# A change to a kernel

A Trainium2 kernel in raw Bass. Each change is traced through the code before it is run; then its result is given, and at the end why.

## The inputs

From the reference program:

~~~python
D_MODEL = 1024
BATCH = 1
SEQ = 512
DEPTH = 1
CHUNK = 64
QBLK = 128
A_QBLK = CHUNK
HEAD_DIM = 64
A_HEADS = 8
A_DIM = A_HEADS * HEAD_DIM
IDX_HEADS = 8
IDX_DIM = 64
TOPK_MAX = 256
B_HEADS = 8
B_DIM = B_HEADS * HEAD_DIM
C_HEADS = 4
C_HEAD_DIM = 128
C_DIM = C_HEADS * C_HEAD_DIM
N_MEM = 256
N_BRANCH = 3
D_FF = ((8 * D_MODEL // 3 + 255) // 256) * 256
REL_BUCKETS = 32
REL_MAX_DIST = 128
EPS = 1e-6
SPLIT_SIZES = (A_DIM, A_DIM, A_DIM, IDX_HEADS * IDX_DIM, IDX_DIM, IDX_HEADS,
               B_DIM, B_DIM, B_DIM, C_DIM, N_BRANCH * D_MODEL)
N_IN = sum(SPLIT_SIZES)
DEPTH_2 = 2
N_A = DEPTH_2 // 2
N_B = DEPTH_2 - N_A
PLE_DIM = 256
ROPE_THETA = 10000.0
A_HEADS_2 = 4
A_DQK = 128
A_DV = 256
A_QK = A_HEADS_2 * A_DQK
A_VW = A_HEADS_2 * A_DV
A_CONV = 4
A_CHUNK = 64
A_COLS = 2 * A_QK + 3 * A_VW + 2 * A_HEADS_2
B_KV_HEADS = 4
B_HD = 128
DILATED_GROUPS = ((128, 1), (512, 4), (2048, 16))
B_GROUPS = len(DILATED_GROUPS)
B_QW = B_GROUPS * B_KV_HEADS * B_HD
def setup_inputs(seed=0):
    out = dict(first_inputs(seed))
    for name, value in second_inputs(seed + 1).items():
        if name != "x":
            out[name + "_2"] = value
    return out
def setup_inputs(seed=0):
    import zlib
    import numpy as np
    out = dict(_drawn_inputs(seed))
    spreads = {}
    factors = {'b_gate': 8.0,
     'g_mem': 8.0,
     'g_mix_post': 3.319,
     'g_ffn_pre': 3.147,
     'g_ffn_post': 4.719,
     'hnorm_a_2': 3.598,
     'norm_kv_2': 8.0,
     'knorm_2': 8.0,
     'norm_b_2': 8.0,
     'qnorm_b_2': 8.0,
     'ple_norm_2': 7.307}
    for name, (base, spread) in spreads.items():
        noise = np.random.default_rng([zlib.crc32(name.encode()), seed]).standard_normal(out[name].shape)
        drawn = base * np.exp(spread * noise) if base else spread * noise
        out[name] = __import__('jax').numpy.asarray(drawn.astype(out[name].dtype))
    for name, factor in factors.items():
        out[name] = (out[name] * factor).astype(out[name].dtype)
    return out
~~~

## The kernel

This version passes the check below. Parts that the changes do not touch are left out, as marked.

~~~python
from contextlib import ExitStack
import math
import numpy as np
import concourse.bass as bass
from concourse import mybir
F32 = mybir.dt.float32
F32R = mybir.dt.float32r
ALU = mybir.AluOpType
ACT = mybir.ActivationFunctionType
AX_X = mybir.AxisListType.X
ds = bass.ds
P = 128
S = 512
# ... lines 14 to 74 left out
ROW_AT = [0, 128, 384, 768]
def constants():
    p, f = np.arange(P)[:, None], np.arange(P)[None, :]
    sq = np.zeros((P, len(SQ), P), np.float32)
    sq[:, SQ["ident"]] = p == f
    sq[:, SQ["ntri"]] = -1.0 * (p >= f)
    sq[:, SQ["nones"]] = -1.0
    sq[:, SQ["bmask"]] = p < f
    sq[:, SQ["mmask"]] = np.where(p <= f, 0.0, NEG)
    sq[:, SQ["adm"]] = np.where((p < 64) & (f >= 64), FILL, 0.0)
    rel = (np.arange(SPAN) - 511).astype(np.int32)
    n = np.abs(rel)
    ratio = np.log(np.maximum(n, 1).astype(np.float32) / np.float32(8)) / np.float32(math.log(16)) * np.float32(8)
    large = np.minimum(8 + ratio.astype(np.float32).astype(np.int32), 15)
    bucket = np.where(rel > 0, 16, 0) + np.where(n < 8, n, large)
    onehot = (np.arange(BUCKETS)[:, None] == bucket[None, ::-1]).astype(np.float32)
    inv = np.float32(10000.0) ** (-np.arange(0, 128, 2, dtype=np.float32) / np.float32(128))
    ang = np.arange(S, dtype=np.float32)[:, None] * inv[None, :]
    rope = np.stack([np.cos(ang), np.sin(ang)], 1).astype(np.float32)
    q, k = p, np.arange(4 * P)[None, :] - 3 * P
    dil = np.zeros((P, 256 + 512 + 512), np.float32)
    dist = q - k
    dil[:, 0:256] = np.where((dist >= 0) & (dist <= 128), 0.0, NEG)[:, 256:]
    for i, r in ((0, 4), (1, 16)):
        dil[:, 256 + 512 * i:768 + 512 * i] = np.where((dist >= 0) & (dist % r == 0), 0.0, NEG)
    pick = np.zeros((4, 4, P), np.float32)
    for h in range(4):
        pick[h, h] = 1.0
    return {"c_sq": sq.reshape(P, -1), "c_onehot": onehot, "c_rope": rope, "c_dil": dil,
            "c_pick": pick.reshape(4, -1)}
def head_and_tile(n):
    return 2 * (n // 8) + n % 2, n % 8 // 2
N_VEC = 12
LAG_T, LAG_OUT = 3, 4
BESIDE_C = [("iq", 0, 0, 5), ("iq", 1, 5, 8), ("aqk", 0, 13, 7)]
BESIDE_A = [("bqk", s, 8 * s, 8) for s in range(4)]
SCORE_STEPS = [6, 7, 8, 9, 10, 11, 14, 15, 16, 17, 18, 19]
IK_W = 72
def in_step(beside, step):
    return [(stage, s, b, k) for stage, s, first, steps in beside for b in range(2) for k in range(KD)
            if first + (KD * b + k) * steps // (2 * KD) == step]
def slabs_begun(beside, step):
    return [p[:2] for p in in_step(beside, step - 1) if p[2:] == (0, 0)]
def slabs_finished(beside, step):
    return [p[:2] for p in in_step(beside, step - 1) if p[2:] == (1, KD - 1)]
def score_pairs(step):
    return [(j, j // 3, 1 + j % 3) for j, at_step in enumerate(SCORE_STEPS) if at_step == step]
def score_bank(j):
    return 2 if j < 6 else 0
def word_of(u):
    return 4 * (u % 4)
def at(base, i, o, unroll=2):
    return base + o + unroll * i, (base + o) % 2, (base + o) // 2 + unroll // 2 * i
def over_slabs(eng, stage, body, first=0, count=None, unroll=2):
    n = COUNT[stage] - first if count is None else count
    full = n // unroll if n > unroll else 0
    if full:
        with eng.Fori(0, full) as i:
            for s in range(unroll):
                body(i, first + s, first + s + unroll * i)
    for s in range(full * unroll, n):
        body(0, first + s, first + s)
def build(nc, A):
    ctx = ExitStack()
    with ctx:
        _program(nc, A, ctx)
def _program(nc, A, ctx):
    SB0 = 16512
    ARENA = 115
    def place(name, kib, words, dtype=F32, parts=P):
        return nc.alloc_sbuf_tensor_at(name, [parts, words], dtype, offset=SB0 + int(kib * 1024))
    def arena(name, kib, words, dtype=F32, parts=P):
        return place(name, ARENA + kib, words, dtype, parts)
    def sem(name):
        return ctx.enter_context(nc.semaphore(name))
    resid = place("resid", 0, NT * D)
    R3 = resid[:].rearrange("p (t d) -> p t d", t=NT)
    raw = place("raw", 16, 2 * SLAB)
    w_hi = place("w_hi", 32, 2 * SLAB, F32R)
    w_lo = place("w_lo", 48, 2 * SLAB, F32R)
    h_hi = place("h_hi", 64, KD * S, F32R)
    h_lo = place("h_lo", 80, KD * S, F32R)
    sq = place("sq", 96, len(SQ) * P)
    dil = place("dil", 99.5, 1280)
    rope = place("rope", 104.5, NT * 128)
    pick = place("pick", 106.5, 4 * P)
    gain_row = place("gain_row", 108.5, D)
    col = place("col", 112.5, V_ROWS)
    SMALL = [113.0]
    def small(name, words):
        t = place(name, SMALL[0], words)
        SMALL[0] += -(-words * 4 // 32) * 32 / 1024
        assert SMALL[0] <= ARENA
        return t
    NN = len(NORMS)
    sumsq = small("sumsq", NN * NT * 4)
    meansq = small("meansq", NN * NT)
    rstd = small("rstd", NN * NT)
    half_neg = small("half_neg", 16)
    iw = small("iw", NT * 8)
    negmax = small("negmax", 16)
    total = small("total", 16)
    inverse = small("inverse", 16)
    gate_bias = small("gate_bias", 2)
    a_col = small("a_col", 16)
    em_col = small("em_col", 16)
    den = small("den", 16)
    den_inv = small("den_inv", 16)
    head_ss = small("head_ss", 16)
    head_ms = small("head_ms", 16)
    head_rs = small("head_rs", 16)
    top8 = small("top8", 24)
    def const(name):
        return sq[:, SQ[name] * P:(SQ[name] + 1) * P]
    ROW = NT * D
    junk = arena("junk", 88, D)
    xs = arena("xs", 0, ROW)
    xs_mem = arena("xs_mem", 40, 2 * D)
    mem_rows = arena("mem_rows", 32, 2 * D)
    vec_rows = arena("vec_rows", 48, P)
    memT_hi = arena("memT_hi", 72, KD * N_MEM, F32R)
    memT_lo = arena("memT_lo", 80, KD * N_MEM, F32R)
    cqT = arena("cqT", 0, 4 * S)
    yc_hi, yc_lo = arena("yc_hi", 0, 4 * S, F32R), arena("yc_lo", 8, 4 * S, F32R)
    mkT, mv = arena("mkT", 64, 4 * N_MEM), arena("mv", 68, 2 * HALF)
    iqT, ikT = arena("iqT", 16, 4 * S), arena("ikT", 24, S)
    relu = arena("relu", 74, 4 * S)
    iw_row = arena("iw_row", 26, S, parts=8)
    masks, work = arena("masks", 48, PACK), arena("work", 53, PACK)
    bqkT = arena("bqkT", 16, 8 * S)
    yb_hi, yb_lo = arena("yb_hi", 16, 4 * S, F32R), arena("yb_lo", 24, 4 * S, F32R)
    bv = arena("bv", 64, NT * HALF)
    stick_a = [arena(f"stick_a{n}", k, PACK) for n, k in enumerate((72, 82, 48, 53))]
    sp_raw, sp_hi, sp_lo = arena("sp_raw", 77, PACK), arena("sp_hi", 87, PACK, F32R), arena("sp_lo", 58, PACK, F32R)
    sums_r = place("sums_r", 103.5, 2 * P, F32R)
    aqkT = arena("aqkT", 32, 8 * S)
    ya_hi, ya_lo = arena("ya_hi", 32, 4 * S, F32R), arena("ya_lo", 40, 4 * S, F32R)
    av = arena("av", 58, NT * HALF)
    onehot = arena("onehot", 54, SPAN, parts=BUCKETS)
    rel_sb = arena("rel_sb", 57, 8, parts=BUCKETS)
    bias_row = arena("bias_row", 60, SPAN, parts=8)
    bias = arena("bias", 66, 8 * S)
    offset = [arena(f"offset{a}", 53 + 2 * a, S) for a in range(2)]
    prob = [arena(f"prob{a}", 82 + 2 * a, S) for a in range(4)]
    probT = [place(f"probT{a}", 99.5 + 2 * a, S) for a in range(2)]
    merged_hi, merged_lo = arena("merged_hi", 48, KD * S, F32R), arena("merged_lo", 64, KD * S, F32R)
    gate = [arena(f"gate{a}", 80 + 2 * a, S) for a in range(2)]
    term, summed = arena("term", 84, S), arena("summed", 86, S)
    rows_out = arena("rows_out", 0, ROW)
    f_hi, f_lo = arena("f_hi", 0, NF * S, F32R), arena("f_lo", 44, NF * S, F32R)
    ff_sig, ff_prod = arena("ff_sig", 88, S), arena("ff_prod", 90, S)
    y_hi, y_lo = [ya_hi, yb_hi, yc_hi], [ya_lo, yb_lo, yc_lo]
    qk2T = arena("qk2T", 0, KD * S)
    V1W = 257
    v1 = arena("v1", 16, NT * 4 * V1W)
    o2, z2 = arena("o2", 33, ROW), arena("z2", 49, ROW)
    conv = [arena(f"conv{a}", 65 + 2 * a, S) for a in range(2)]
    convsig = [arena(f"convsig{a}", 69 + 2 * a, S) for a in range(2)]
    decay = [arena("decay0", 65, PACK), place("decay1", 80, PACK)]
    wts = [arena("wts0", 70, PACK), place("wts1", 85, PACK)]
    rows4 = [arena(n, 75 + 2 * i, S, parts=4) for i, n in enumerate(["i_row", "f_row", "nf_row", "a_row", "m_row", "em_row"])]
    i_row, f_row, nf_row, a_row, m_row, em_row = rows4
    y2_hi, y2_lo = arena("y2_hi", 0, KD * S, F32R), arena("y2_lo", 65, KD * S, F32R)
    ple_proj, ple_gate = arena("ple_proj", 33, ROW), arena("ple_gate", 49, ROW)
    p_rows = place("p_rows", 64, NT * 256)
    pT_hi, pT_lo = place("pT_hi", 68, 2 * S, F32R), place("pT_lo", 72, 2 * S, F32R)
    hk_hi, hk_lo = arena("hk_hi", 0, KD * S, F32R), arena("hk_lo", 16, KD * S, F32R)
# ... lines 242 to 252 left out
    prob3T = [place(f"prob3T{a}", 80 + 2 * a, S) for a in range(2)]
    prob_y = place("prob_y", 84, S)
    y3_hi, y3_lo = place("y3_hi", 64, 4 * S, F32R), place("y3_lo", 72, 4 * S, F32R)
    banks = ctx.enter_context(nc.psum_tensor("banks", [P, 8, 512], F32))
# ... lines 257 to 305 left out
    def diagonals(buf):
        return [buf[:, 0:1024].rearrange("p (t c) -> p t c", t=2)[:, :, 0:P],
                buf[:, TILE_AT[3]:TILE_AT[3] + 2 * P].rearrange("p (t c) -> p t c", t=2)]
# ... lines 309 to 404 left out
    def _(pool):
# ... lines 406 to 441 left out
        def keep_causal(buf, done, strict):
            for part in diagonals(buf):
# ... lines 444 to 517 left out
        for step in range(16):
# ... lines 519 to 521 left out
            buf = prob3[u % 4]
            pool.wait_ge(at_exp, u + 1)
            pool.tensor_tensor(buf[:, S:S + n], buf[:, S:S + n], buf[:, S + n:S + 2 * n], ALU.add).then_inc(w_sum, 1)
            pool.wait_ge(w_sum, 2 * step + 1)
            pool.tensor_tensor(buf[:, S + n - n0:S + n], buf[:, S + n - n0:S + n], buf[:, S - n0:S], ALU.add).then_inc(w_sum, 1)
# ... lines 527 to 530 left out
    def _(pe):
# ... lines 532 to 568 left out
        def rows_of(buf):
            return lambda t: buf[:, t * D:(t + 1) * D]
# ... lines 571 to 1037 left out
    def _(act):
# ... lines 1039 to 1119 left out
        def exponents(u, buf, n):
            act.wait_ge(at_neg, u + 1)
            act.activation(buf[:, 0:n], buf[:, 0:n], ACT.Exp, bias=negmax[:, word_of(u):word_of(u) + 1], scale=-1.0,
# ... lines 1123 to 1194 left out
        act.dma_start(bias[:].rearrange("p (h j) -> p h j", h=8), bass.AP(scratch, 1, [[1, P], [SPAN, 8], [1, S]])).then_inc(ld_bias, 16)
# ... lines 1196 to 1249 left out
        act.dma_start(dil[:], A["c_dil"]).then_inc(ld_late, 16)
# ... lines 1251 to 1441 left out
        for step in range(16 + LAG_OUT):
# ... lines 1443 to 1445 left out
            if step < 16:
                u = U_D + step
                n = (step % 4 + 1) * P
                buf = prob3[u % 4]
                b = word_of(u)
                packed = buf[:, S - min(n, 256):S + 2 * n]
# ... lines 1452 to 1457 left out
    def _(dve):
# ... lines 1459 to 1510 left out
        def normalise(u, buf, n):
# ... lines 1512 to 1514 left out
            dve.tensor_scalar(buf[:, 0:n], buf[:, 0:n], inverse[:, b:b + 1], None, ALU.mult).then_inc(at_norm, 1)
# ... lines 1516 to 1818 left out
            for t in range(NT):
                wait_tile(dve, plain_stage, t)
                ins = dve.tensor_copy(ple_proj[:, t * D + 512:(t + 1) * D], banks[:, 2 * t + 1, :])
            ins.then_inc(ev_v, 1)
            transposed_lo(g_name, KD, V_GAIN[g_name], h_hi, h_lo)
            dve.wait_ge(ev_v, EV_V[plain_stage] + 1)
            gates, proj = (b[:].rearrange("p (t d) -> p t d", t=NT) for b in (ple_gate, ple_proj))
            for j in range(2 * NT):
                t, c = j % NT, slice(512 * (j // NT), 512 * (j // NT) + 512)
                if j == NT and gate_stage == "pg0":
                    transposed_lo("kv3", 4, V_GAIN["kv3"], hk_hi, hk_lo)
                dve.wait_ge(ev_a, EV_A[gate_stage] + j + 1)
                link(dve.tensor_tensor(gates[:, t, c], gates[:, t, c], proj[:, t, c], ALU.mult))
                dve.tensor_tensor(R3[:, t, c], R3[:, t, c], gates[:, t, c], ALU.add).then_inc(r_cols, 1)
        gated_addition("wout2", "g0", "pg0", "pp0")
        dve.wait_ge(r_cols, 8)
        kv_root = mean_squares("kv3")
        transposed_lo("kv3", KD, V_GAIN["kv3"], hk_hi, hk_lo, first=4)
        scaled_rows("kv3", kv_root, resid, xs_b)
        def rope_tables(gain):
            cos_sin = rope[:].rearrange("p (t s c) -> p t s c", t=NT, s=2)
            gains = gain_row[:, gain:gain + P].rearrange("p (s c) -> p s c", s=2)
            gc, gs = (b[:].rearrange("p (t s c) -> p t s c", t=NT, s=2) for b in (rope_gc, rope_gs))
            for half in range(2):
                cos, sin = cos_sin[:, :, 0, :], cos_sin[:, :, 1, :]
                own, other = (gains[:, s, :].unsqueeze(1).broadcast_to([P, NT, 64]) for s in (half, 1 - half))
                dve.tensor_tensor(gc[:, :, half, :], cos, own, ALU.mult)
                ins = dve.scalar_tensor_tensor(out=gs[:, :, half, :], in0=sin, scalar=1.0 if half else -1.0, in1=other,
                                               op0=ALU.mult, op1=ALU.mult)
            link(ins)
        def rope_rows(group):
            dst = k3 if group == 0 else q3[group - 1]
            half = 0 if group == 0 else (group + 1) % 2
            for t in range(NT):
                bank, turned = banks[:, 4 * half + t, :], rope_u[t % 2]
                x = bank.rearrange("p (h c) -> p h c", h=4)
                u = turned[:].rearrange("p (h c) -> p h c", h=4)
                gc = rope_gc[:, t * P:(t + 1) * P].unsqueeze(1).broadcast_to([P, 4, P])
                gs = [rope_gs[:, t * P + 64 * k:t * P + 64 * k + 64].unsqueeze(1).broadcast_to([P, 4, 64]) for k in range(2)]
                dve.wait_ge(rp_sq, 4 * group + t + 1)
                dve.tensor_tensor(u[:, :, 0:64], x[:, :, 64:128], gs[0], ALU.mult)
                link(dve.tensor_tensor(u[:, :, 64:128], x[:, :, 0:64], gs[1], ALU.mult))
                link(dve.tensor_tensor(x, x, gc, ALU.mult))
                dve.tensor_tensor(dst[:, t * HALF:(t + 1) * HALF], bank, turned[:], ALU.add).then_inc(ev_v, 1)
                ins = dve.tensor_reduce(head_ss[:, 4 * t:4 * t + 4], rope_sq[:, t * HALF:(t + 1) * HALF].rearrange("p (h c) -> p h c", h=4),
                                        AX_X, ALU.add)
            link(ins)
            dve.tensor_scalar(head_ms[:, 0:16], head_ss[:, 0:16], 1.0 / P, EPS, ALU.mult, ALU.add).then_inc(rp_ms, 1)
        dve.wait_ge(ld_gain, 64)
        dve.wait_ge(ld_late, 48)
        rope_tables(0)
        rope_rows(0)
        dve.wait_ge(ev_v, EV_V["kv3"] + 4)
        rope_tables(P)
        transposed_lo("b3", KD, V_GAIN["b3"], h_hi, h_lo)
        for t in (1, 3):
            wait_tile(dve, "kv3", t, 1)
            dve.tensor_scalar(v3[:, t * HALF:(t + 1) * HALF], banks[:, 4 + t, :], root_of("kv3", t), None, ALU.mult).then_inc(ev_v, 1)
        rope_rows(1)
        rope_rows(2)
        transposed_lo("p1", 2, None, pT2_hi, pT2_lo)
        rope_rows(3)
        for s in range(COUNT["z3"]):
            dve.wait_ge(ev_a, EV_A["z3"] + s + 1)
            part = z3T[:, 2 * s * S:2 * (s + 1) * S]
            dve.tensor_tensor(part, flat[:, 2048 + 1024 * s:3072 + 1024 * s], part, ALU.mult).then_inc(ev_v, 1)
        dve.wait_ge(rp_Tc, 16)
        for step in range(16 + LAG_OUT):
            if step < 16:
                u, t = U_D + step, step % 4
                n = (t + 1) * P
                n0 = min(n, 256)
                b = word_of(u)
                dve.wait_ge(at_log, u + 1)
                dve.wait_ge(at_tr, u - 3)
                buf, b0 = prob3[u % 4], 3 * (u % 2)
                if t == 3:
                    parts = [(buf[:, 256:256 + 1280], flat[:, b0 * 512 + 256:b0 * 512 + 1536], dil[:])]
                elif t == 2:
                    parts = [(buf[:, S - 256:S], banks[:, b0, 0:256], dil[:, 0:256]),
# ... lines 1899 to 1906 stand in the diff
                                                   accum_out=negmax[:, b + i:b + i + 1])
                    if i < len(parts) - 1:
                        link(ins)
                ins.then_inc(at_neg, 1)
            if 2 <= step <= 17:
                u, t = U_D + step - 2, (step - 2) % 4
                n = (t + 1) * P
                b, buf = word_of(u), prob3[u % 4]
                dve.wait_ge(at_exp, u + 1)
                link(dve.reciprocal(inverse[:, b:b + 1], total[:, b:b + 1]))
                dve.wait_ge(w_sum, 2 * (step - 1))
                dve.tensor_scalar(buf[:, S:S + n], buf[:, S:S + n], inverse[:, b:b + 1], None, ALU.mult).then_inc(at_norm, 1)
            if (step - LAG_OUT) % 4 == 3 and step >= LAG_OUT:
                h = (step - LAG_OUT) // 4
                y, hi, lo = prob_y[:], y3_hi[:, h * S:(h + 1) * S], y3_lo[:, h * S:(h + 1) * S]
                dve.wait_ge(at_out, U_D + 4 * h + 4)
                dve.tensor_tensor(y, banks[:, 7, :], z3T[:, h * S:(h + 1) * S], ALU.mult).then_inc(at_y, 1)
                dve.wait_ge(at_y, h + 1)
                link(dve.tensor_copy(hi, y))
                dve.tensor_tensor(lo, y, hi.bitcast(F32), ALU.subtract).then_inc(at_lo, 1)
        gated_addition("wout3", "g1", "pg1", "pp1")
_INS = ["x", "mem", "rel_bias", "g_mix_pre", "w_in", "b_gate", "g_mem", "w_mem_kv", "w_up_a", "w_up_b", "w_up_c", "w_out",
        "g_mix_post", "g_ffn_pre", "w_ffn_in", "w_ffn_out", "g_ffn_post", "p_2", "norm_a_2", "w_in_a_2", "conv_a_2",
        "b_gate_a_2", "hnorm_a_2", "w_out_a_2", "norm_kv_2", "w_kv_2", "knorm_2", "norm_b_2", "w_in_b_2", "qnorm_b_2",
        "w_out_b_2", "ple_norm_2", "w_ple_gate_2", "w_ple_2"]
_FLAT = {"x": 1, "mem": 1, "g_mix_pre": 1, "w_in": 1, "b_gate": 1, "g_mem": 1, "w_mem_kv": 1, "w_up_a": 1, "w_up_b": 1, "w_up_c": 1,
         "w_out": 1, "g_mix_post": 1, "g_ffn_pre": 1, "w_ffn_in": 1, "w_ffn_out": 1, "g_ffn_post": 1, "norm_a_2": 1,
         "w_in_a_2": 1, "conv_a_2": 1, "b_gate_a_2": 1, "hnorm_a_2": 1, "w_out_a_2": 1, "norm_b_2": 1, "w_in_b_2": 1,
         "qnorm_b_2": 1, "w_out_b_2": 1}
def kernel(**inputs):
    import numpy as _np
    import concourse.bacc as _bacc
    from concourse import mybir as _mybir
    from concourse.bass_utils import run_bass_kernel_spmd as _run
    nc = _bacc.Bacc("TRN2", target_bir_lowering=False, num_devices=1)
    arrays, aps = {}, {}
    laid_out = {}
    for name in _INS:
        a = _np.asarray(inputs[name])
        a = a.reshape(a.shape[1:]) if name in _FLAT else a
        if name == "p_2":
            a = a.reshape(a.shape[0], a.shape[2], a.shape[3])
        laid_out[name] = _np.ascontiguousarray(a)
    laid_out.update(constants())
    for name, a in laid_out.items():
        arrays[f"in_{name}"] = a
        aps[name] = nc.dram_tensor(f"in_{name}", a.shape, _mybir.dt.from_np(a.dtype), kind="ExternalInput").ap()
    out = nc.dram_tensor("out", (1, S, D), _mybir.dt.float32, kind="ExternalOutput").ap()
    aps["out"] = out[0]
    build(nc, aps)
    r = _run(nc, [arrays], core_ids=[0])
    return r.results[0]["out"]
~~~

## The check

Each version is built for the chip and then run in the instruction-level simulator with its race detector on. The run must end, and the outputs must be finite and agree with the reference within bounds. A version can fail by a data race, a semaphore race, a deadlock, NaN or inf, wrong values, a read of memory that it has not written, or a refusal by the build. The simulator fills memory that was never written with NaN and refuses most reads of bytes that still belong to an earlier tile.

## Change 1, to the kernel above

~~~diff
--- before.py
+++ after.py
@@ -1899,8 +1899,8 @@
                              (buf[:, S:S + 2 * n].rearrange("p (w c) -> p w c", w=2), banks[:, b0 + 1:b0 + 3, 0:n],
                               dil[:, 256:].rearrange("p (w c) -> p w c", w=2)[:, :, S - n:S])]
                 else:
-                    masks_3 = bass.AP(dil, 256 - n, [[1280, P], [512, 3], [1, n]])
-                    parts = [(buf[:, S - n:S + 2 * n].rearrange("p (w c) -> p w c", w=3), banks[:, b0:b0 + 3, 0:n], masks_3)]
+                    parts = [(buf[:, S - n:S + 2 * n].rearrange("p (w c) -> p w c", w=3), banks[:, b0:b0 + 3, 0:n],
+                              dil[:].rearrange("p (w c) -> p w c", w=5)[:, 0:5:2, 256 - n:256])]
                 for i, (packed, logits, mask) in enumerate(parts):
                     ins = dve.tensor_tensor_reduce(out=packed, in0=logits, in1=mask, scale=-scale_c,
                                                    scalar=3.0e38 if i == 0 else negmax[:, b:b + 1], op0=ALU.add, op1=ALU.min,
~~~

### Trace

1. There is one hunk, in VectorE's step loop, in the `else` branch reached when `t` is 0 or 1.
   - The name `masks_3 = bass.AP(dil, 256 - n, [[1280, P], [512, 3], [1, n]])` goes away.
   - The third member of the `parts` tuple becomes `dil[:].rearrange("p (w c) -> p w c", w=5)[:, 0:5:2, 256 - n:256]`.
   - The output view of `buf` and the input `banks[:, b0:b0 + 3, 0:n]` keep their text. No wait, increment, semaphore, bank or allocation is altered.

2. Which trips take the branch: `t = step % 4` and `n = (t + 1) * P`. Step 0 has t=0, n=128; step 1 has t=1, n=256; steps 2 and 3 take the other two branches. The pattern repeats at steps 4, 8 and 12. The last trips are step 12 (n=128) and step 13 (n=256), so only n=128 and n=256 matter.

3. The removed pattern, in fp32 words within a partition of `dil`: it starts at `256 - n`, takes three windows 512 apart, and each is n long.
   - n=128: [128,256), [640,768), [1152,1280).
   - n=256: [0,256), [512,768), [1024,1280).
   - The partition step of 1280 is the row of `place("dil", 99.5, 1280)`.

4. The new pattern: does splitting into five windows give the same starts? 1280 / 5 = 256, so w steps by 256 words. `0:5:2` picks w = 0, 2, 4, which start at 0, 512 and 1024. The inner slice adds `256 - n`.
   - n=128: 0+128=128, 512+128=640, 1024+128=1152, each 128 long.
   - n=256: 0, 512, 1024, each 256 long.
   - These are the sets of step 3, word for word. The last window ends at 1280, the end of the row, so nothing runs out of bounds.

5. Does the stepped slice count three windows? Indices 0, 2 and 4 lie below 5, so Python slice counting gives 3. A count rounded down would give 2 and clash with the `w=3` of the output. Indexing is described as NumPy-like, under which the count is 3. The AP implementation itself is not printed, so a small residue remains here.

6. Do the three operands agree in shape? `buf[:, S - n:S + 2 * n]` is 3n words split by `w=3`: for n=128 it is words 384 to 768, [128, 3, 128]; for n=256 it is words 256 to 1024, [128, 3, 256]. The logits are [128, 3, n] over banks b0 to b0+2, with b0 either 0 or 3. The mask is [128, 3, n]. All agree.

7. Is the mask content what each group needs? `constants()` puts the first group's mask in words 0:256, the r=4 group in 256:768 and the r=16 group in 768:1280. The windows end at 256, 768 and 1280, the tail of each group's mask, where the columns nearest the query tile lie. This is also what the t=2 branch takes: `dil[:, 256:]` split in two, then `S - n:S`, ending at 768 and 1280.

8. Operand legality: the Trainium skill's SBUF page takes the partitions from dim 0 alone, with later dims as element steps. Here dim 0 steps one 1280-word row and the later steps are 512 and 1, with the largest reach inside the row. Starts are multiples of 4 bytes. The instruction still has one PSUM tensor input and one SBUF input, as the PSUM page requires of VectorE.

9. Who writes the bytes first? `dil` shares space from 99.5 KiB with `probT`, so a stale read could be suspected. The load is `act.dma_start(dil[:], A["c_dil"]).then_inc(ld_late, 16)`, and VectorE runs `dve.wait_ge(ld_late, 48)` before `rope_tables(0)`, ahead of this loop. The other increments of `ld_late` are left out. The changed operand reads exactly the old words at the same program point, so it adds no access needing a new order.

10. Does anything still name `masks_3`? Its only printed use is in the removed tuple, and the following loop unpacks `packed, logits, mask`. The `accum_out`, `link(ins)` and `at_neg` lines are untouched, with one part in this branch, so the count per step stays one.

11. Weighing: no race, count or value changes follow. The riskiest new access is the stepped mask read, closed by `w=5` over 1280 words with `0:5:2` giving starts 0, 512 and 1024. The residue is the slice implementation at build time. The forecast is a pass.

Verdict before the run: it passes the check (chance of passing: 96 in 100).

### Result

The version passed the check. It also gave the right result on a Trainium2 chip.

## Why change 1 passed

A near version read memory that it had not written, or went out of bounds:

~~~text
RuntimeError: Attempt to read data for sbuf tensor dil_by_bank_57 (id: 14) accessed memory that's potentially conflicting with
  - dil_56 (line 145, 
~~~

From that version to this one:

~~~diff
--- before.py
+++ after.py
@@ -156,5 +156,5 @@
     h_lo = place("h_lo", 80, KD * S, F32R)
     sq = place("sq", 96, len(SQ) * P)
-    dil, dil_by_bank = place("dil", 99.5, 1280), place("dil_by_bank", 99.5, 1536)
+    dil = place("dil", 99.5, 1280)
     rope = place("rope", 104.5, NT * 128)
     pick = place("pick", 106.5, 4 * P)
@@ -1901,5 +1901,5 @@
                 else:
                     parts = [(buf[:, S - n:S + 2 * n].rearrange("p (w c) -> p w c", w=3), banks[:, b0:b0 + 3, 0:n],
-                              dil_by_bank[:].rearrange("p (w c) -> p w c", w=3)[:, :, 256 - n:256])]
+                              dil[:].rearrange("p (w c) -> p w c", w=5)[:, 0:5:2, 256 - n:256])]
                 for i, (packed, logits, mask) in enumerate(parts):
                     ins = dve.tensor_tensor_reduce(out=packed, in0=logits, in1=mask, scale=-scale_c,
~~~

The mask read could break in two ways: by picking the wrong words of `dil`, or by reaching the right words through a tensor that did not write them.

The words hold by arithmetic. `dil` has 1280 words per partition, so `w=5` gives windows of 256, and `[:, 0:5:2, 256 - n:256]` starts at 128, 640 and 1152 for n=128, and at 0, 512 and 1024 for n=256. The removed `bass.AP(dil, 256 - n, [[1280, P], [512, 3], [1, n]])` names the same words, and both end at 1280 at most.

The name holds because the read still goes through `dil`, which `act.dma_start(dil[:], A["c_dil"])` fills.

The near version read the same addresses through `place("dil_by_bank", 99.5, 1536)`: its `w=3` also gives windows 512 apart. That tensor lies over `dil` and runs 256 words into `rope`, and no printed line writes under its name. The message names the read of `dil_by_bank_57` as "potentially conflicting" with `dil_56`. The rule comes from the message and from the check's statement that most reads of bytes that still belong to an earlier tile are refused. The numbers alone would have been right. The near version on a chip: not run.

The trace in hindsight. Steps 3 and 4 decided it: the old and new windows are equal word for word. Step 9 supplies the other half, since the read stays under the name `dil` that the load writes, although it does not spell out the checker's rule on names. Step 5's doubt, whether `0:5:2` counts three windows, is settled by the build and the right result. Step 9 leaves the other `ld_late` increments unseen; it rests on the old read standing at the same program point, which the pass bears out in the simulator and the chip run in its result.

To carry over. When a hand-built access pattern is rewritten as a view, recompute start, step and end for each size used, and check that the view is taken from the tensor whose name the writer used, not from a second tensor placed over the same bytes.
